# A change to a kernel

A Trainium2 kernel in raw Bass. Each change is traced through the code before it is run; then its result is given, and at the end why.

## The inputs

From the reference program:

~~~python
D_MODEL = 1024
BATCH = 1
SEQ = 256
DEPTH = 1
DEC_BATCH = 8
DEC_SEQ = 4
PAST_LEN = 2048
PAGE_SIZE = 128
D_MIX = D_MODEL
GLA_WIDTH = D_MIX // 2
GLA_HEADS = 4
GLA_DV = GLA_WIDTH // GLA_HEADS
GLA_KDIM = GLA_WIDTH // 2
GLA_DK = GLA_KDIM // GLA_HEADS
GLA_LOWRANK = 16
GLA_NORMALIZER = 16.0
HGRN_WIDTH = D_MIX - GLA_WIDTH
HGRN_EXPAND = 128
HGRN_HEADS = HGRN_WIDTH // HGRN_EXPAND
HGRN_DK = HGRN_EXPAND
HGRN_FDIM = HGRN_HEADS * HGRN_DK
HGRN_DV = HGRN_WIDTH // HGRN_HEADS
D_IN = 2 * GLA_KDIM + 2 * GLA_WIDTH + GLA_LOWRANK + 2 * HGRN_FDIM + 2 * HGRN_WIDTH
CHUNK = 64
N_EXPERTS = 32
TOP_K = 4
D_FF = D_MODEL
SWIGLU_LIMIT = 7.0
SWIGLU_ALPHA = 1.702
MOE_BLOCK = 128
PLE_DIM = 256
EPS = 1e-6
kernel_name = 'hymba_gla_hgrn2_moe_ple_step'
_drawn_inputs = setup_inputs
def setup_inputs(seed: int = 0) -> dict:
    key = jax.random.key(seed)
    ks = jax.random.split(key, 25)
    f32 = jnp.float32
    def nrm(k, shape, scale):
        return jax.random.normal(k, shape, f32) * scale
    return {
        'x_prompt': nrm(ks[0], (BATCH, SEQ, D_MODEL), 1.0),
        'x_sample': nrm(ks[1], (DEC_BATCH, DEC_SEQ, D_MODEL), 1.0),
        'p_prompt': nrm(ks[2], (DEPTH, BATCH, SEQ, PLE_DIM), 1.0),
        'p_sample': nrm(ks[3], (DEPTH, DEC_BATCH, DEC_SEQ, PLE_DIM), 1.0),
        'state_gla': nrm(ks[4], (DEPTH, DEC_BATCH, GLA_HEADS, GLA_DK, GLA_DV), 0.5),
        'state_hgrn': nrm(ks[5], (DEPTH, DEC_BATCH, HGRN_HEADS, HGRN_DK, HGRN_DV), 0.5),
        'g_mix': 1.0 + nrm(ks[6], (DEPTH, D_MODEL), 0.1),
        'w_in': nrm(ks[7], (DEPTH, D_MODEL, D_IN), D_MODEL ** -0.5),
        'w_gk2': nrm(ks[8], (DEPTH, GLA_LOWRANK, GLA_KDIM), GLA_LOWRANK ** -0.5),
        'b_gk2': nrm(ks[9], (DEPTH, GLA_KDIM), 0.1),
        'gn_gla': 1.0 + nrm(ks[10], (DEPTH, GLA_DV), 0.1),
        'lb_logits': nrm(ks[11], (DEPTH + 1, HGRN_FDIM), 0.1),
        'gn_hgrn': 1.0 + nrm(ks[12], (DEPTH, HGRN_DV), 0.1),
        'w_out': nrm(ks[13], (DEPTH, D_MIX, D_MODEL), D_MIX ** -0.5),
        'g_ffn': 1.0 + nrm(ks[14], (DEPTH, D_MODEL), 0.1),
        'w_router': nrm(ks[15], (DEPTH, D_MODEL, N_EXPERTS), D_MODEL ** -0.5),
        'b_router': nrm(ks[16], (DEPTH, N_EXPERTS), 0.01),
        'w_gu': nrm(ks[17], (DEPTH, N_EXPERTS, D_MODEL, 2 * D_FF), D_MODEL ** -0.5),
        'b_gu': nrm(ks[18], (DEPTH, N_EXPERTS, 2 * D_FF), 0.02),
        'w_dn': nrm(ks[19], (DEPTH, N_EXPERTS, D_FF, D_MODEL), D_FF ** -0.5),
        'b_dn': nrm(ks[20], (DEPTH, N_EXPERTS, D_MODEL), 0.02),
        'g_ple': 1.0 + nrm(ks[21], (DEPTH, D_MODEL), 0.1),
        'w_ple_gate': nrm(ks[22], (DEPTH, D_MODEL, D_MODEL), D_MODEL ** -0.5),
        'w_ple_proj': nrm(ks[23], (DEPTH, PLE_DIM, D_MODEL), PLE_DIM ** -0.5),
        'g_final': 1.0 + nrm(ks[24], (D_MODEL,), 0.1),
    }
def setup_inputs(seed=0):
    import zlib
    import numpy as np
    out = dict(_drawn_inputs(seed))
    spreads = {}
    factors = {'b_gu': 6.013, 'b_dn': 6.925, 'g_ple': 3.56}
    for name, (base, spread) in spreads.items():
        noise = np.random.default_rng([zlib.crc32(name.encode()), seed]).standard_normal(out[name].shape)
        drawn = base * np.exp(spread * noise) if base else spread * noise
        out[name] = __import__('jax').numpy.asarray(drawn.astype(out[name].dtype))
    for name, factor in factors.items():
        out[name] = (out[name] * factor).astype(out[name].dtype)
    return out
~~~

## The kernel

This version passes the check below. Parts that the changes do not touch are left out, as marked.

~~~python
from contextlib import ExitStack
import concourse.bass as bass
from concourse import mybir
F32 = mybir.dt.float32
I32 = mybir.dt.int32
U32 = mybir.dt.uint32
ALU = mybir.AluOpType
ACT = mybir.ActivationFunctionType
AX_X = mybir.AxisListType.X
P = 128
BANK = 512
EPS = 1e-6
SLOTS = 64
SWIGLU_LIMIT = 7.0
SWIGLU_ALPHA = 1.702
GLA_NORMALIZER = 16.0
CHUNK = 64
class Links:
    def __init__(self, eng, sem, base=0):
        self.eng, self.sem, self.base, self.n = eng, sem, base, 0
    def add(self, ins):
        self.n += 1
        ins.then_inc(self.sem, 1)
    def wait(self):
        self.eng.wait_ge(self.sem, self.base + self.n)
def build(nc, io, out):
    D = io["x_prompt"].shape[2]
    L = io["x_prompt"].shape[1]
    SB, SL = io["x_sample"].shape[:2]
    S = SB * SL
    T = L + S
    E = io["w_router"].shape[2]
    FF = io["w_dn"].shape[2]
    PLE = io["w_ple_proj"].shape[1]
    GH, GK, GV = io["state_gla"].shape[2:]
    HH, HK, HV = io["state_hgrn"].shape[2:]
    RANK = io["w_gk2"].shape[1]
    KD = D // P
    KF = FF // P
    TT = L // P
    NT = TT + 1
    NCH = L // CHUNK
    PAIRS = GH * GK // P
    HEADS = GH + HH
    KU = PAIRS + HH
    TOPK = 4
    BLOCKS = -(-T // SLOTS)
    assert GV == HV == HK == P and GK * 2 == P and L == TT * P and S == 32 and BANK >= T
    assert TT == 2 and HEADS == KD == SB == 8
    tiles = [(t * P, P) for t in range(TT)] + [(L, S)]
    G = 4
# ... lines 52 to 60 left out
    NG = len(group_cols)
    Z_Q1, Z_K1, Z_Q2, Z_F2, Z_V, Z_I2, Z_G1, Z_G2 = 0, 2, 4, 8, 12, 16, 20, 24
    NZ = NG * G
    WSLOTS = 4
    GU_UNITS, DN_UNITS = KD // 2, 2
    UNITS = GU_UNITS + DN_UNITS
    ROWS_GU, ROWS_DN = D // P // GU_UNITS, FF // P // DN_UNITS
    RUN = 2 * ROWS_GU
    UCOLS = ROWS_GU * 2 * FF
    UHALF = UCOLS // 2
    assert UCOLS == ROWS_DN * D and ROWS_GU == 2 and ROWS_DN == 4 and UHALF == 2 * FF
    with ExitStack() as ctx:
        def sb(name, shape, dt=F32):
            return ctx.enter_context(nc.sbuf_tensor(name, shape, dt))
        def sem(name):
            return ctx.enter_context(nc.semaphore(name))
        ring = sb("ring", [P, UNITS * UCOLS])
        at = [0]
        def carve(*dims):
            n = 1
            for d in dims:
                n *= d
            v = ring[:, at[0]:at[0] + n]
            at[0] += n
            if len(dims) == 1:
                return v
            names = "abcd"[:len(dims)]
            return v.rearrange("p (" + " ".join(names) + ") -> p " + " ".join(names),
                               **{k: d for k, d in zip(names, dims)})
        z = carve(NZ, T)
        decay_start = at[0]
        lam = carve(KU, T)
        cum = carve(KU, T)
        at[0] = decay_start
        kend_tok = carve(TT, KU * P)
        at[0] = decay_start + TT * 2 * KU * P
        kend_smp = carve(2, P)
        at[0] = max(at[0], decay_start + 2 * KU * T)
# ... lines 99 to 106 left out
        s_hist = carve(KU, NCH, P)
        assert at[0] <= UNITS * UCOLS
        at[0] = hist_start
        gs = carve(3, PAIRS, T)
        p_tok = carve(NT, PLE)
        assert at[0] <= hist_start + KU * NCH * P
        assert at[0] <= UNITS * UCOLS
        assert HEADS * T <= TT * 2 * KU * P and S * 4 == P
        osq = ring[:, decay_start:decay_start + HEADS * T].rearrange("p (h t) -> p h t", t=T)
        att = z[:, 0:HEADS, :]
        o_raw = z[:, Z_V:Z_V + HEADS, :]
        wst = sb("wst", [P, WSLOTS, KD, P])
        blk = wst[:].rearrange("p a b c -> p (a b c)")
        bc = KD * SLOTS
        gbuf, ubuf, sbuf, hidT, xrow, yrow = (blk[:, i * bc:(i + 1) * bc] for i in range(6))
        y2 = [blk[:, (4 + 2 * i) * bc:(6 + 2 * i) * bc] for i in range(2)]
        assert 8 * bc <= WSLOTS * KD * P and KF == KD and bc == BANK == D // 2 == FF // 2
        tok = sb("tok", [P, NT, D])
        hT = sb("hT", [P, KD, T])
        aT = sb("aT", [P, KD, T])
        acc = sb("acc", [P, KD, T])
        s0 = sb("s0", [P, 2, SB, P])
        QUAD = 4
# ... lines 130 to 142 left out
        def front_only(n):
            v = misc[:, misc_at[0]:misc_at[0] + n]
            misc_at[0] += n
            assert misc_at[0] <= UHALF
            return v
        smp = front_only(2 * P).rearrange("p (i k) -> p i k", i=2)
# ... lines 149 to 154 left out
        v_smp = tok[:, TT, 0:2 * P].rearrange("p (i v) -> p i v", i=2)
# ... lines 156 to 158 left out
        ident = sb("ident", [P, P])
        ones = sb("ones", [P, P])
# ... lines 161 to 168 left out
        eps = sb("eps", [P, 1])
        NV = 4 * KD + PAIRS + 2 * HH + 2
        vec_rows = front_only(P)[0:NV]
        vecT = sb("vecT", [P, NV])
        V_MIX, V_FFN, V_PLE, V_FIN, V_BGK = 0, KD, 2 * KD, 3 * KD, 4 * KD
        V_LB = V_BGK + PAIRS
        V_GN = V_LB + 2 * HH
# ... lines 176 to 208 left out
        ps = ctx.enter_context(nc.psum_tensor("ps", [P, 8, BANK], F32))
# ... lines 210 to 240 left out
        z_copied = sem("z_copied")
# ... lines 242 to 260 left out
        o_done = sem("o_done")
        o_copied = sem("o_copied")
        osq_ready = sem("osq_ready")
        oss_ready = sem("oss_ready")
        orinv_ready = sem("orinv_ready")
        o_ready = sem("o_ready")
# ... lines 267 to 343 left out
        block = ctx.enter_context(nc.Block())
        LOOP_G = 5
        LATE = LOOP_G * G
        Z_BANK = (0, 0, 0, 4, 0)
        SQ0 = 2
        SQ_LAST = SQ0 + KD + KD // 2
        SUM_BANK = (7, 0, 7)
        P_BANK = (0, 1, 5, 0, 1, 0, 1, 0)
        O_BANK = (2, 3, 2, 3, 2, 3, 2, 3)
        O_SUMS = (4, 0)
        XN_BANK = (2, 6, 4)
        RANK_BANK = 3
        COUNT_BANK = 7
        CB_BANK = (6, 7, 4, 5)
        LAST_BANK = (0, 6, 2, 4)
        XG_BANK = (2, 3, 6, 7)
        PAIRS_E = E // 2
        BIAS_PAIR = PAIRS_E // 2
        HALF_Q = QUAD // 2
        def u_place(k, half):
            return (4, 6, 2)[k % 3] + half
        def gathered(g, j):
            return j + 1 if g == 0 else QUAD * g + 2 + j + 1
        def sel_made(g):
            return NT + 1 + g
        CB_ALL = (PAIRS_E - 1) * (KD // 2)
        U_ALL = E * UNITS
        def wide_src(e, j):
            n = RUN * P
            return io["w_gu"][0, e, j * n:(j + 1) * n, :].rearrange("(p k) n -> p (k n)", k=RUN)
        def unit_src(e, c):
            if c < GU_UNITS:
                return wide_src(e, c // 2)[:, c % 2 * UCOLS:(c % 2 + 1) * UCOLS]
            c, n = c - GU_UNITS, ROWS_DN * P
            return io["w_dn"][0, e, c * n:(c + 1) * n, :].rearrange("(p k) n -> p (k n)", k=ROWS_DN)
        V_SLOT, H_ONCE, S_ONCE = range(UNITS, UNITS + 3)
# ... lines 380 to 384 left out
        FIRST = (3, 4, 5, H_ONCE, 0, 1, 2, V_SLOT, S_ONCE)
        LOADS = (3, 4, 5, 0, 1, 2, H_ONCE, V_SLOT, S_ONCE)
# ... lines 387 to 389 left out
        LAST_SLOT = E - 2
        ROW_BANK = [5] * (E - 1) + [2]
        ORDER = [(0, c) for c in range(GU_UNITS)]
# ... lines 393 to 396 left out
        def used(e, c):
            return nth[e, c] + 1
        def wide(u):
            e, c = ORDER[u]
            return e in WIDE and c < GU_UNITS
        WIDE = range(16, E - 1)
        pairs = [(0, 1), (2, 3), (4, 5)]
        slot_of, before, turn, sem_of = [], [], [], []
# ... lines 405 to 435 left out
        def weights(e, c, k):
            return slots[slot_of[nth[e, c]]][k]
        def wait_weights(eng, e, c):
            u = nth[e, c]
            eng.wait_ge(place_loaded[sem_of[u]], 16 * turn[u])
            if slot_of[u] == S_ONCE:
                eng.wait_ge(state_loaded[1], 16 * 2)
        def most_rows(eng):
            eng.wait_ge(cnt_ready, 1)
            return eng.value_load(cnt_i[0:1, E:E + 1], min_val=0, max_val=T)
        def overflow_blocks(eng, most, body, after=None):
            n = eng.alloc_register(f"blocks_{eng.engine.name}")
            eng.reg_mov(n, 0)
            with eng.If(most > SLOTS):
                with eng.Fori(0, E) as e:
                    c = eng.value_load(cnt_i[0:1, bass.ds(e, 1)], min_val=0, max_val=T)
                    with eng.Fori(1, BLOCKS) as j:
                        with eng.If(c > j * SLOTS):
                            body(eng.snap(n, min_val=0, max_val=E * BLOCKS), e, j)
                            eng.reg_add(n, n, 1)
                if after:
                    after(eng.snap(n, min_val=1, max_val=E * BLOCKS))
        VEC_PARTS, row = [], 0
# ... lines 459 to 462 left out
        def load_vec_rows(eng, parts):
            for name, row, n in parts:
                a = io[name]
                src = a.rearrange("(r p) -> r p", p=P) if len(a.shape) == 1 else a.rearrange("a (r p) -> (a r) p", p=P)
                eng.dma_start(vec_rows[row:row + n, :], src).then_inc(vec_loaded, 16)
        @block.sync
        def _(sp):
            cols = [(io["w_in"], c0 + j * P) for c0 in group_cols for j in range(G)]
            cols += [(io["w_out"], j * P) for j in range(WSLOTS)]
            def load_cols(i):
                w, c0 = cols[i]
                if i >= WSLOTS:
                    sp.wait_ge(z_done, i - WSLOTS + 1)
                sp.dma_start(wst[:, i % WSLOTS], w[0, :, c0:c0 + P].rearrange("(c p) n -> p c n", p=P)) \
                    .then_inc(w_loaded[i % WSLOTS], 16)
            def state_dram(gla, hgrn, u):
                if u < PAIRS:
                    return gla[0][:, 2 * u:2 * u + 2].rearrange("b h k v -> (h k) b v")
                return hgrn[0][:, u - PAIRS].rearrange("b k v -> k b v")
            def load_state(u):
                sp.dma_start(states[u], state_dram(io["state_gla"], io["state_hgrn"], u)).then_inc(state_loaded[u], 16)
            sp.dma_start(tok[:, 0, :], io["x_prompt"][0, 0:P, :]).then_inc(x0_loaded, 16)
            load_vec_rows(sp, VEC_PARTS[0:4])
            for i in range(LATE + G):
                load_cols(i)
                if i == NZ // 2:
                    for u in range(2):
                        load_state(u)
            sp.wait_ge(att_done, HEADS)
            for u in range(2, KU):
                load_state(u)
# ... lines 494 to 496 left out
            sp.dma_start(out[2][0, 0].rearrange("(u h) k v -> (h k) u v", h=2), s_hist[:, 0:PAIRS, NCH - 1, :]) \
                .then_inc(sp_stored, 16)
            sp.dma_start(out[3][0, 0].rearrange("h k v -> k h v"), s_hist[:, PAIRS:KU, NCH - 1, :]).then_inc(sp_stored, 16)
            def store_state(u):
                sp.wait_ge(su_used, u + 1 if u < PAIRS else HH + u + 1)
                sp.dma_start(state_dram(out[4], out[5], u), states[u]).then_inc(s0_stored, 16)
# ... lines 503 to 509 left out
            def load_first(u):
                (e, c), i = ORDER[u], slot_of[u]
                if i == S_ONCE:
                    sp.dma_start(slots[i][0], unit_src(e, c)[:, 0:UHALF]).then_inc(state_loaded[0], 16)
                    sp.dma_start(slots[i][1], unit_src(e, c)[:, UHALF:UCOLS]).then_inc(state_loaded[1], 16)
                else:
                    sp.dma_start(places[i], unit_src(e, c)).then_inc(place_loaded[i], 16)
            for u in range(PAIRS, KU):
                store_state(u)
            load_cols(NZ + 3)
            for i in LOADS:
                if i == 3:
                    sp.wait_ge(s0_stored, 16 * KU)
                if i == 4:
                    sp.wait_ge(o_done, HEADS)
                    sp.wait_ge(sp_stored, 16 * 2)
                    sp.dma_start(w_out_late[1], io["w_out"][0, :, 6 * P:8 * P].rearrange("(c p) n -> p c n", p=P)) \
                        .then_inc(u_loaded[V_SLOT + 1], 16)
                if i == 0:
                    sp.wait_ge(o_ready, HEADS)
                if i == H_ONCE:
                    sp.wait_ge(h_done, 4)
                if i == V_SLOT:
                    sp.wait_ge(h_done, KD)
# ... lines 534 to 537 left out
            for u in range(len(FIRST), U_ALL):
# ... lines 539 to 542 left out
                if wide(u):
                    i = slot_of[u]
                    sp.dma_start(ring[:, i * UCOLS:(i + 2) * UCOLS], wide_src(e, c // 2)).then_inc(place_loaded[sem_of[u]], 16)
                elif u == U_ALL - 1:
                    sp.dma_start(slots[slot_of[u]][0], unit_src(e, c)[:, 0:UHALF]).then_inc(place_loaded[slot_of[u]], 16)
# ... lines 548 to 550 left out
            def load_ple(c):
                sp.dma_start(pg_slots[c].rearrange("p (c n) -> p c n", c=2),
                             io["w_ple_gate"][0, 2 * c * P:(2 * c + 2) * P, :].rearrange("(c p) n -> p c n", p=P)) \
                    .then_inc(w_loaded[c], 16)
# ... lines 555 to 558 left out
            def load_block(n, e, j):
                sp.wait_ge(u_used, U_ALL)
                for c in range(KD // 2):
                    sp.wait_ge(w_loaded[c], 16 * (ple_turn[c] + 1))
                sp.wait_ge(ov_sel, n * 2 + 1)
                for c in range(UNITS):
                    sp.dma_start(places[c], unit_src(e, c)).then_inc(u_loaded[c], 16)
            def reload_ple(n):
                sp.wait_ge(ov_added, n * KD)
                for c in range(KD // 2):
                    load_ple(c)
            overflow_blocks(sp, most, load_block, reload_ple)
            def store_half(t, half):
                sp.wait_ge(out_copied[t], half + 1)
                sp.dma_start(out[0][0, t * P:(t + 1) * P, half * BANK:(half + 1) * BANK], tok[:, t, half * BANK:(half + 1) * BANK]) \
                    .then_inc(out_stored, 16)
# ... lines 575 to 645 left out
        def _(act):
# ... lines 647 to 659 left out
            def inv_rms(k):
                if k != 1:
                    act.preload_act_table_set("natural_log_exp_and_others")
                act.wait_ge(ss_ready, k + 1)
                to, src = (slice(0, E), slice(E, 2 * E)) if k == 1 else (slice(0, P), slice(0, P))
                lk.add(act.activation(lnbuf[to], ps[src, SUM_BANK[k], 0:T], ACT.Ln, bias=eps[src, 0:1], scale=1.0 / D))
                lk.wait()
                act.activation(rinv[to], lnbuf[to], ACT.Exp, scale=-0.5).then_inc(rinv_ready, 1)
            act.wait_ge(xT_copied, KD)
            for c in (0, 4):
                act.activation(squares[:, c:c + 4, :], hT[:, c:c + 4, :], ACT.Square).then_inc(sq_ready, 1)
            act.dma_start(w_rt[:], io["w_router"][0].rearrange("(c p) n -> p c n", p=P)).then_inc(small_loaded, 16)
            act.dma_start(b_rt[:], io["b_router"][0:1, :].to_broadcast([P, E])).then_inc(small_loaded, 16)
# ... lines 673 to 677 left out
            act.wait_ge(lb_ready, 1)
            act.activation(lbt[:, 1:3], lbt[:, 1:3], ACT.Exp).then_inc(lb_exp, 1)
            act.wait_ge(r1_done, 1)
            act.copy(r1T[:], ps[:, 7, 0:T]).then_inc(r1_copied, 1)
            act.wait_ge(gs_bias, 1)
            lk.add(act.activation(gs[:, 2], gs[:, 1], ACT.Exp, scale=-1.0))
            lk.wait()
            act.activation(gs[:, 2], gs[:, 2], ACT.Ln, bias=ones[:, 0:1], scale=1.0).then_inc(gs_exp, 1)
            def copy_groups(g0, g1):
                for g in range(g0, g1):
                    for j in range(G):
                        act.wait_ge(z_done, g * G + j + 1)
                        act.copy(z[:, g * G + j, :], ps[:, Z_BANK[g] + j, 0:T]).then_inc(z_copied, 1)
            act.wait_ge(z_copied, G)
            copy_groups(1, 3)
            act.wait_ge(z_copied, 3 * G)
            act.activation(e_q[:, 2:6, :], z[:, Z_Q2:Z_Q2 + G, :], ACT.Sigmoid).then_inc(sig_ready, 1)
            act.activation(e_k[:, 2:6, :], z[:, Z_F2:Z_F2 + G, :], ACT.Sigmoid).then_inc(sig_ready, 1)
            act.wait_ge(forget_ready, 1)
            act.activation(lam[:, PAIRS:KU, :], lam[:, PAIRS:KU, :], ACT.Ln).then_inc(lnf_ready, 1)
            act.wait_ge(cum_ready, 1)
            act.activation(e_b, cum, ACT.Exp).then_inc(e_ready, 1)
            act.wait_ge(d1_ready, 1)
            act.activation(e_q, lam, ACT.Exp).then_inc(e_ready, 1)
            act.activation(e_k, lam, ACT.Exp, scale=-1.0).then_inc(e_ready, 1)
            copy_groups(3, 4)
            act.wait_ge(d3_ready, 1)
            act.activation(e_end, lam, ACT.Exp).then_inc(e_ready, 1)
            copy_groups(4, 5)
            act.wait_ge(z_copied, LATE)
            act.activation(acc[:, 0:G, :], z[:, Z_I2:Z_I2 + G, :], ACT.Sigmoid).then_inc(sig_ready, 1)
            def copy_late(i, bank):
                act.wait_ge(z_done, LATE + i + 1)
                act.copy(z[:, LATE + i, :], ps[:, bank, 0:T]).then_inc(z_copied, 1)
            for i in range(G):
                copy_late(i, (6, 7, 0, 1)[i])
            act.wait_ge(z_copied, LATE + G)
            act.wait_ge(v_ready, 1)
            act.activation(acc[:, 0:G, :], z[:, Z_G1:Z_G1 + G, :], ACT.Sigmoid).then_inc(sig_ready, 1)
            def heads_rinv(i):
                act.preload_act_table_set("natural_log_exp_and_others")
                act.wait_ge(oss_ready, 4 * (i + 1))
                a = osq[:, 4 * i:4 * (i + 1), :]
                lk.add(act.activation(a, ps[:, O_SUMS[i]:O_SUMS[i] + 4, 0:T], ACT.Ln, bias=eps[:, 0:1], scale=1.0 / P))
                lk.wait()
                act.activation(a, a, ACT.Exp, scale=-0.5).then_inc(orinv_ready, 1)
            def copy_heads(*heads):
                for h in heads:
                    act.wait_ge(o_done, h + 1)
                    act.copy(o_raw[:, h, :], ps[:, O_BANK[h], 0:T]).then_inc(o_copied, 1)
                    act.activation(osq[:, h, :], ps[:, O_BANK[h], 0:T], ACT.Square).then_inc(osq_ready, 1)
            for k in range(3):
                copy_late(G + k, k % 2)
                copy_heads(2 * k, 2 * k + 1)
            heads_rinv(0)
            copy_late(G + 3, 1)
            copy_heads(6, 7)
            act.wait_ge(z_copied, NZ)
            act.activation(z[:, Z_G2:Z_G2 + G, :], z[:, Z_G2:Z_G2 + G, :], ACT.Sigmoid).then_inc(sig_ready, 1)
            heads_rinv(HEADS // 4 - 1)
            for c in range(KD):
                act.wait_ge(h_ready, c + 1)
                act.activation(squares[:, c, :], hT[:, c, :], ACT.Square).then_inc(sq_ready, 1)
            inv_rms(1)
            act.wait_ge(rc_done, 1)
            act.copy(rcol[:, 0:TT], ps[:, 0, 0:TT * P:P]).then_inc(rc_copied, 1)
            act.copy(rcol[0:S, TT:NT], ps[0:S, 0, TT * P:TT * P + 1]).then_inc(rc_copied, 1)
            act.wait_ge(rc_copied, 2)
            for t, (t0, n) in enumerate(tiles):
                act.wait_ge(xn_done, t + 1)
                act.activation(tok[0:n, t, :].rearrange("n (j k p) -> n j k p", k=RUN, p=P),
                               ps[0:n, XN_BANK[t]:XN_BANK[t] + 2, :].rearrange("p b n -> p (b n)")
                               .rearrange("n (j p k) -> n j k p", k=RUN, p=P), ACT.Copy,
                               scale=rcol[0:n, t:t + 1]).then_inc(xn_copied, 1)
                if t == 0:
                    act.wait_ge(pk_ready, 1)
                    act.activation(pk[:], pk[:], ACT.Exp).then_inc(pk_exp, 1)
            def copy_gathered(g, j):
                act.wait_ge(xg_done, gathered(g, j))
                n = HALF_Q if g == 0 else QUAD
                bank = XG_BANK[j] if g == 0 else 2
                act.copy(xsT[g % 2][:, 2 * j:2 * j + 2, 0:n, :], ps[:, bank, 0:2 * n * SLOTS].rearrange("p (c x s) -> p c x s", c=2, x=n)) \
                    .then_inc(xs_copied, 1)
            def copy_second(i):
                act.wait_ge(xg_done, QUAD + i + 1)
                act.copy(xsT[0][:, 4 * i:4 * i + 4, HALF_Q:QUAD, :], ps[:, 2, :].rearrange("p (c x s) -> p c x s", c=4, x=HALF_Q)) \
                    .then_inc(xs_copied, 1)
            def copy_rows(e):
                act.wait_ge(u_used, used(e, UNITS - 1))
                to = y2[e // 2 % 2][(e % 2) * SLOTS:(e % 2 + 1) * SLOTS]
                if e < E - 1:
                    for half in range(2):
                        act.copy(to[:, half * BANK:(half + 1) * BANK], ps[half * SLOTS:(half + 1) * SLOTS, 5, :]).then_inc(yr_copied, 1)
                else:
                    for n0 in (0, BANK // 2):
                        act.copy(to[:, n0:n0 + BANK // 2], ps[0:SLOTS, ROW_BANK[e], n0:n0 + BANK // 2]).then_inc(yr_copied, 1)
            for j in range(QUAD):
                copy_gathered(0, j)
            def copy_pp(e):
                if PP0 <= e < PP0 + KD:
                    act.wait_ge(pp_done, e - PP0 + 1)
                    act.copy(acc[:, e - PP0, :], ps[:, 4, 0:T]).then_inc(pp_copied, 1)
            for e in range(E):
                act.wait_ge(gate_ready, e + 1)
                act.activation(sbuf, gbuf, ACT.Sigmoid, scale=SWIGLU_ALPHA).then_inc(sigm_ready, 1)
                if e == 0:
                    act.wait_ge(gateT_done, 1)
                    for q in range(P // E):
                        act.copy(gateT[q * E:(q + 1) * E, :], ps[0:E, 4, 0:T]).then_inc(gateT_copied, 1)
                else:
                    copy_pp(e - 1)
                    if e < E - 1:
                        copy_rows(e - 1)
                act.wait_ge(hT_done, e + 1)
                act.copy(hidT if e < E - 1 else hid_last, ps[:, 3, :]).then_inc(hT_copied, 1)
                if e == E - 1:
                    copy_rows(e - 1)
# ... lines 795 to 862 left out
        def _(pe):
            def mm(o, lhsT, rhs, start, stop):
                return pe.matmul(o, lhsT, rhs, start=start, stop=stop, skip_group_check=True)
            def unit(h):
                return h // 2 if h < GH else h - GH + PAIRS
            def dk(i):
                return slice(i * GK, (i + 1) * GK)
            pe.wait_ge(consts_ready, 1)
            def keep_busy(bank, n):
                for i in range(n):
                    mm(ps[:, bank, BANK - P:BANK], ident[:], ident[:], True, True)
            keep_busy(KD - 1, 9)
            pe.wait_ge(x0_loaded, 16)
            def turn_x(c, t):
                t0, n = tiles[t]
                return pe.transpose(ps[:, c, t0:t0 + n], tok[0:n, t, c * P:(c + 1) * P], ident[0:n, 0:n])
# ... lines 879 to 891 left out
            def project_chunk(j, a, base=0):
                for c in range(KD):
                    if a is acc and j == 0:
                        pe.wait_ge(xg0_ready, c + 1)
                    ins = mm(ps[:, base + j, 0:T], wst[:, j, c, :], a[:, c, :], c == 0, c == KD - 1)
                ins.then_inc(z_done, 1)
# ... lines 898 to 932 left out
            def late_product(i, bank, c):
                if c == 0:
                    pe.wait_ge(w_loaded[i % G], 16 * (LOOP_G + i // G + 1))
                ins = mm(ps[:, bank, 0:T], wst[:, i % G, c, :], aT[:, c, :], c == 0, c == KD - 1)
                if c == KD - 1:
                    ins.then_inc(z_done, 1)
            def project_late(i, bank):
                for c in range(KD):
                    late_product(i, bank, c)
# ... lines 942 to 966 left out
            for u in range(PAIRS):
# ... lines 968 to 971 left out
                for i in range(2):
                    r = slice((2 * u + i) * S, (2 * u + i + 1) * S)
                    mm(ps[r, 2 * u + i, L:T], e_k[dk(i), u, L:T], qr_pad[dk(i), u, i, L:T], True, True).then_inc(att_done, 1)
            for h in range(GH, HEADS):
                b, u = h % 4, unit(h)
# ... lines 977 to 979 left out
                r = slice((h % 4) * S, (h % 4 + 1) * S)
                mm(ps[r, b, L:T], e_k[:, u, L:T], e_q[:, u, L:T], True, True).then_inc(att_done, 1)
            pe.wait_ge(z_copied, LATE + 2)
            k = 0
            for u in range(KU):
                v0 = 2 * u * P if u < PAIRS else (GH + u - PAIRS) * P
                for t in range(TT):
                    if k == 2:
                        pe.wait_ge(att_masked, HEADS)
                    if k >= 3:
                        pe.wait_ge(s_copied_u, k - 2)
# ... lines 991 to 1000 left out
                    k += 1
            def q_decayed(h):
                return qb_pad[:, unit(h), h % 2, :] if h < GH else e_b[:, unit(h), :]
            pe.wait_ge(z_copied, LATE + G)
            for i in range(2):
                for h in range(4 * i, 4 * i + 4):
                    pe.wait_ge(state_loaded[unit(h)], 16)
                if i == 1:
                    pe.wait_ge(s_ready, 1)
                for half in range(2):
                    for j in range(4):
                        h = 4 * i + j
                        ins = mm(ps[j * S:(j + 1) * S, 2 * i + half, :], q_decayed(h)[:, L:T],
                                 states[unit(h)].rearrange("p b v -> p (b v)")[:, half * BANK:(half + 1) * BANK], True, True)
                ins.then_inc(si_done, 1)
            def head_intra(h):
                b = O_BANK[h]
                r = slice((h % 4) * S, (h % 4 + 1) * S)
                for t in range(TT):
                    mm(ps[:, b, t * P:(t + 1) * P], tok[:, t, h * P:(h + 1) * P], att[:, h, t * P:(t + 1) * P], t == 0, False)
                mm(ps[:, b, L:T], v_smp[r, h // 4, :], att[r, h, L:T], False, False)
            def head_inter(h, n):
                r = dk(h % 2) if h < GH else slice(0, P)
                mm(ps[:, O_BANK[h], n * CHUNK:(n + 1) * CHUNK], s_hist[r, unit(h), n - 1, :],
                   q_decayed(h)[r, n * CHUNK:(n + 1) * CHUNK], False, False)
            def head_samples(h):
                mm(ps[:, O_BANK[h], L:T], smp[:, h // 4, :], ident[:, (h % 4) * S:(h % 4 + 1) * S], False, True).then_inc(o_done, 1)
            def state_products(half):
                for j in range(HH):
                    r = slice(j * S, (j + 1) * S)
                    ins = mm(ps[:, 4 + j, :], kend_smp[r, 1, :],
                             vmask[r, 1, half * 4:half * 4 + 4, :].rearrange("p b v -> p (b v)"), True, True)
                ins.then_inc(su_done, 1)
            def head_sums(i):
                for h in range(4 * i, 4 * i + 4):
                    pe.wait_ge(osq_ready, h + 1)
                    pe.wait_ge(o_copied, h + 1)
                    mm(ps[:, O_SUMS[i] + h % 4, 0:T], ones[:], osq[:, h, :], True, True).then_inc(oss_ready, 1)
            pe.wait_ge(s_ready, 1)
            pe.wait_ge(vm_ready, 2)
            for half in range(2):
                for h in range(GH):
                    r, k = slice(h * S, (h + 1) * S), slice((h % 2) * GK, (h % 2 + 1) * GK)
                    ins = mm(ps[k, 4 + 2 * (h // 2) + half, :], kend_smp[r, 0, k],
                             vmask[r, 0, half * 4:half * 4 + 4, :].rearrange("p b v -> p (b v)"), True, True)
            ins.then_inc(su_done, 1)
            def two_heads(h):
                for heads in [(h, h + 1)] if h < GH else [(h,), (h + 1,)]:
                    for i in heads:
                        if h:
                            pe.wait_ge(o_copied, i - 1)
                            pe.wait_ge(osq_ready, i - 1)
                        head_intra(i)
                    for n in range(1, NCH):
                        for i in heads:
                            head_inter(i, n)
                    for i in heads:
                        head_samples(i)
            pe.wait_ge(smp_ready, 1)
            project_late(4, 0)
            pe.wait_ge(smp_ready, 2)
            two_heads(0)
            project_late(5, 1)
            pe.wait_ge(su_used, PAIRS)
            state_products(0)
            two_heads(2)
            pe.wait_ge(z_copied, LATE + 5)
            project_late(6, 0)
            pe.wait_ge(su_used, PAIRS + HH)
            state_products(1)
            two_heads(4)
            pe.wait_ge(su_used, PAIRS + 2 * HH)
            head_sums(0)
            pe.wait_ge(z_copied, LATE + 6)
            project_late(7, 1)
            two_heads(6)
            pe.wait_ge(z_copied, NZ)
            head_sums(1)
            def halves(bank, lhsT, rhs0, rhs1, start, stop):
                mm(ps[0:SLOTS, bank, :], lhsT, rhs0, start, stop)
                return mm(ps[SLOTS:P, bank, :], lhsT, rhs1, start, stop)
            def stream_chunk(c):
                pe.wait_ge(sq_ready, SQ0 + c + 1)
                pe.wait_ge(xg_ready, c + 1)
                ins = mm(ps[E:2 * E, SUM_BANK[1], 0:T], ones[:, 0:E], squares[:, c, :], c == 0, c == KD - 1)
                if c == KD - 1:
                    ins.then_inc(ss_ready, 1)
                ins = mm(ps[0:E, 1, 0:T], w_rt[:, c, :], aT[:, c, :], c == 0, c == KD - 1)
                if c == KD - 1:
                    ins.then_inc(lg_done, 1)
            def out_bank(c):
                return 4 + (c if c < 4 else c % 2)
            def out_weights(c, h):
                if c < 4:
                    return wst[:, (NZ + c) % WSLOTS, h, :]
                return w_out_late[(c - 4) // 2][:, h, (c % 2) * P:(c % 2 + 1) * P]
            def project_out(c, h0, h1):
                for h in range(h0, h1):
                    if c == 0:
                        pe.wait_ge(o_ready, h + 1)
                    ins = mm(ps[:, out_bank(c), 0:T], out_weights(c, h), acc[:, h, :], h == 0, h == HEADS - 1)
                return ins
            def rows_chunk(c, t):
                t0, n = tiles[t]
                return pe.transpose(ps[0:n, XN_BANK[t] + c // 4, (c % 4) * P:(c % 4 + 1) * P], aT[:, c, t0:t0 + n], ident[:])
            pe.wait_ge(orinv_ready, 1)
            for c in range(4):
                pe.wait_ge(w_loaded[(NZ + c) % WSLOTS], 16 * (NG + 1))
                project_out(c, 0, HEADS // 2)
            pe.wait_ge(orinv_ready, 2)
            for c in range(4):
                project_out(c, HEADS // 2, HEADS).then_inc(h_done, 1)
            for c in range(4, KD):
                pe.wait_ge(u_loaded[V_SLOT + (c - 4) // 2], 16)
                pe.wait_ge(h_ready, c - 3 if c < 6 else c - 1)
                project_out(c, 0, HEADS).then_inc(h_done, 1)
                chunks = range(0 if c == 4 else c - 1, c)
                for k in chunks:
# ... lines 1119 to 1139 left out
            def add_bias():
                for b, half in ((0, 0), (1, 1), (0, 1), (1, 0)):
                    r = slice(half * SLOTS, (half + 1) * SLOTS)
                    mm(ps[r, b, :], ehot[r], bgu[r, b * BANK:(b + 1) * BANK], True, False)
# ... lines 1144 to 1184 left out
            def gather_second(i):
                pe.wait_ge(sel_ready, NT + 1)
                pe.wait_ge(xs_copied, QUAD + i)
                w = HALF_Q * SLOTS
                for c in range(4):
                    for t in range(NT):
                        ins = mm(ps[:, 2, c * w:(c + 1) * w], tok[:, t, (4 * i + c) * P:(4 * i + c + 1) * P],
                                 sel[:, t, HALF_Q:QUAD].rearrange("p x s -> p (x s)"), t == 0, t == NT - 1)
                ins.then_inc(xg_done, 1)
            def combine(p, c, bank):
                ins = mm(ps[:, bank, 0:T], y2[p % 2][:, c * P:(c + 1) * P], selT[:], True, p != BIAS_PAIR)
                if p == BIAS_PAIR:
                    if c == 2:
                        pe.wait_ge(bdn_loaded, 16 * 4)
                    r = slice(c // 2 * E, (c // 2 + 1) * E)
                    ins = mm(ps[:, bank, 0:T], b_dn[r, (c % 2) * P:(c % 2 + 1) * P], gateT[r, :], False, True)
                return ins
# ... lines 1202 to 1234 left out
            def hid_cols(k):
                return ubuf.rearrange("p (f k) -> p k f", k=ROWS_DN)[:, k, :]
            def turn_hidden(e):
                pe.wait_ge(hid_ready, e + 1)
                if e >= 2:
                    pe.wait_ge(st_copied, e // 2)
                for k in range(ROWS_DN):
                    ins = pe.transpose(ps[:, 3, k * P:(k + 1) * P], hid_cols(k), ident[:])
                ins.then_inc(hT_done, 1)
# ... lines 1244 to 1381 left out
                def final_chunk(c):
                    pe.wait_ge(fin_ready, c + 1)
                    if c == KD // 2:
                        pe.wait_ge(pg_scaled, 3)
                    for t, (t0, n) in enumerate(tiles):
                        b = (6, 2)[t] + c // 4 if t < TT else (4, 5)[c // 4]
                        ins = pe.transpose(ps[0:n, b, (c % 4) * P:(c % 4 + 1) * P], fin[:, c, t0:t0 + n], ident[:])
                    return ins
                def final_sums(c, start, stop):
                    for t, (t0, n) in enumerate(tiles):
                        ins = mm(ps[0:n, 1, t:t + 1], squares[:, c, t0:t0 + n], ones[:, 0:1], start and t == 0, stop)
                    return ins
# ... lines 1394 to 1425 left out
        def _(dve):
# ... lines 1427 to 1482 left out
            def by_chunk(a):
                return ((a[:, :, 0:L].rearrange("p u (n c) -> p u n c", c=CHUNK), NCH, CHUNK),
                        (a[:, :, L:T].rearrange("p u (n c) -> p u n c", c=SL), SB, SL))
# ... lines 1486 to 1533 left out
            for h in range(HEADS):
# ... lines 1535 to 1537 left out
                r = slice((h % 4) * S, (h % 4 + 1) * S)
                dve.copy_predicated(att[r, h, L:T], maski[r, P:P + S], ps[r, h % 4, L:T]).then_inc(att_masked, 1)
            k = 0
            for u in range(KU):
# ... lines 1542 to 1555 left out
            for i in range(2):
# ... lines 1557 to 1560 left out
                lk.wait()
                dve.tensor_reduce(smp[:, i, :], smp_tmp.rearrange("p b v -> p v b"), AX_X, ALU.add).then_inc(smp_ready, 1)
                dve.wait_ge(smp_ready, i + 1)
            def decay_state(u):
                st = states[u]
                lk.add(dve.tensor_tensor(st, st, dec[:, u, NCH:NCH + SB].unsqueeze(2).to_broadcast([P, SB, P]), ALU.mult))
            def head_norm(h):
                dve.wait_ge(orinv_ready, h // 4 + 1)
                gn = vecT[:, V_GN + (h >= GH):V_GN + (h >= GH) + 1]
                lk.add(dve.scalar_tensor_tensor(o_raw[:, h, :], o_raw[:, h, :], gn, osq[:, h, :], ALU.mult, ALU.mult))
                lk.wait()
                dve.tensor_tensor(acc[:, h, :], o_raw[:, h, :], z[:, Z_G1 + h, :], ALU.mult).then_inc(o_ready, 1)
            for u in range(PAIRS):
                decay_state(u)
                lk.wait()
                dve.wait_ge(su_done, 1)
                src = ps[:, 4 + 2 * u:6 + 2 * u, :].rearrange("p b (s v) -> p (b s) v", v=P)
                dve.tensor_tensor(states[u], states[u], src, ALU.add).then_inc(su_used, 1)
            for u in range(PAIRS, KU):
                decay_state(u)
# ... lines 1581 to 1584 left out
                    st = states[PAIRS + j][:, half * 4:half * 4 + 4, :]
                    dve.tensor_tensor(st, st, ps[:, 4 + j, :].rearrange("p (s v) -> p s v", v=P), ALU.add).then_inc(su_used, 1)
                if half == 0:
                    dve.wait_ge(sig_ready, 4)
                    g1 = z[:, Z_G1:Z_G1 + GH, :]
                    lk.add(dve.tensor_tensor(g1, g1, acc[:, 0:GH, :], ALU.mult))
                    lk.wait()
            for h in range(HEADS // 2):
                head_norm(h)
            dve.wait_ge(sig_ready, 5)
            for h in range(HEADS // 2, HEADS):
                head_norm(h)
            dve.wait_ge(o_ready, HEADS)
            def seed(e):
                dve.wait_ge(gate_ready, e)
                dve.wait_ge(up_ready, 2 * e - 1)
                for b in range(2):
                    dve.stream_shuffle(ps[:, b, :], bgu[:, b * BANK:(b + 1) * BANK], [e] * 32).then_inc(bias_ready, 1)
            lk.add(dve.tensor_tensor(pick[:], ident[:, 0:E], ident[:, SLOTS:SLOTS + E], ALU.add))
            lk.wait()
            dve.tensor_copy(ehot[:], pick[:, 0:1].to_broadcast([P, SLOTS])).then_inc(bias_ready, 1)
            dve.wait_ge(bgu_loaded, 16 * 4)
            dve.wait_ge(rows_zeroed, 1)
            for c in range(KD):
                dve.wait_ge(h_done, c + 1)
                dve.tensor_tensor(hT[:, c, :], hT[:, c, :], ps[:, 4 + (c if c < 4 else c % 2), 0:T], ALU.add).then_inc(h_ready, 1)
                dve.wait_ge(h_ready, c + 1)
                dve.tensor_scalar(aT[:, c, :], hT[:, c, :], vecT[:, V_FFN + c:V_FFN + c + 1], None, ALU.mult).then_inc(xg_ready, 1)
            dve.wait_ge(lg_done, 1)
            dve.tensor_copy(lgs, ps[0:E, 1, 0:T]).then_inc(lgs_ready, 1)
# ... lines 1615 to 1668 left out
            def select(g):
                dve.tensor_tensor(sel[:], iota1[:, 0:SLOTS].unsqueeze(1).unsqueeze(1).to_broadcast([P, NT, QUAD, SLOTS]),
                                  rankp[:, :, g * QUAD:(g + 1) * QUAD].unsqueeze(3).to_broadcast([P, NT, QUAD, SLOTS]),
                                  ALU.is_equal).then_inc(sel_ready, 1)
            def add_half(p, half):
                k = 4 * p + 2 * half
                if k:
                    dve.wait_ge(rows_added, k)
                dve.wait_ge(cb_done, k + 1)
                a = hT[:, 4 * half + 2:4 * half + 4, :]
                dve.tensor_tensor(a, a, ps[:, CB_BANK[2]:CB_BANK[2] + 2, 0:T], ALU.add).then_inc(rows_added, 1)
                dve.wait_ge(cb_done, k + 2)
                a = hT[:, 4 * half:4 * half + 2, :]
                dve.tensor_tensor(a, a, ps[:, CB_BANK[0]:CB_BANK[0] + 2, 0:T], ALU.add).then_inc(rows_added, 1)
# ... lines 1683 to 1762 left out
                def finish(c):
                    dve.wait_ge(pg_sig, c + 1)
                    lk.add(dve.tensor_tensor(pgt[:, c % 2], pgt[:, c % 2], acc[:, c, :], ALU.mult))
                    lk.wait()
                    dve.tensor_tensor(hT[:, c, :], hT[:, c, :], pgt[:, c % 2], ALU.add).then_inc(h3_ready, 1)
                    dve.wait_ge(h3_ready, c + 1)
                    if c == KD - 1:
                        dve.tensor_tensor(squares[:, c, :], hT[:, c, :], hT[:, c, :], ALU.mult).then_inc(sq_ready, 1)
                    dve.tensor_scalar(fin[:, c, :], hT[:, c, :], vecT[:, V_FIN + c:V_FIN + c + 1], None, ALU.mult) \
                        .then_inc(fin_ready, 1)
                def add_square(c):
                    dve.wait_ge(sq_ready, SQ_LAST + c + 1)
                    if c > 1:
                        dve.wait_ge(sq_summed, c + 1)
                    dve.tensor_tensor(squares[:, 0, :], squares[:, 0, :], squares[:, c, :], ALU.add).then_inc(sq_summed, 1)
# ... lines 1778 to 1797 left out
_INS = ["x_prompt", "x_sample", "p_prompt", "p_sample", "state_gla", "state_hgrn", "g_mix", "w_in", "w_gk2", "b_gk2",
        "gn_gla", "lb_logits", "gn_hgrn", "w_out", "g_ffn", "w_router", "b_router", "w_gu", "b_gu", "w_dn", "b_dn",
        "g_ple", "w_ple_gate", "w_ple_proj", "g_final"]
def kernel(**inputs):
# ... lines 1802 to 1806 left out
    for name in _INS:
        a = np.ascontiguousarray(inputs[name])
        arrays[f"in_{name}"] = a
        io[name] = nc.dram_tensor(f"in_{name}", a.shape, mybir.dt.from_np(a.dtype), kind="ExternalInput").ap()
# ... lines 1811 to 1813 left out
    out = [nc.dram_tensor(f"out_{i}", tuple(s), F32, kind="ExternalOutput").ap() for i, s in enumerate(shapes)]
# ... lines 1815 to 1818 left out
~~~

## The check

Each version is built for the chip and then run in the instruction-level simulator with its race detector on. The run must end, and the outputs must be finite and agree with the reference within bounds. A version can fail by a data race, a semaphore race, a deadlock, NaN or inf, wrong values, a read of memory that it has not written, or a refusal by the build. The simulator fills memory that was never written with NaN and refuses most reads of bytes that still belong to an earlier tile. The race detector takes semaphore waits and drains, with what follows from them, as order. Queue order serves between TensorE's matmuls and transposes, except in the row-tile case below; on another engine it does not order a compute instruction's write after an earlier compute instruction's read, whatever the distance. It also counts as data races, when nothing orders them, two engines on one PSUM bank and 32-partition quadrant, reads included; two matmuls from different row tiles of one tiling mode into one bank and quadrant; and two Pool instructions in which different Q7 cores both read or both write the same 16 partitions, the cores being counted from each operand's start partition. A wait on an engine's compute instruction covers its earlier compute instructions. Most reads of SBUF or PSUM bytes last written under another tensor's name are refused, padding included.

## Change 1, to the kernel above

~~~diff
--- before.py
+++ after.py
@@ -113,6 +113,8 @@
         assert at[0] <= UNITS * UCOLS
         assert HEADS * T <= TT * 2 * KU * P and S * 4 == P
         osq = ring[:, decay_start:decay_start + HEADS * T].rearrange("p (h t) -> p h t", t=T)
+        assert (HEADS + 2) * T <= TT * 2 * KU * P
+        osum = ring[:, decay_start + HEADS * T:decay_start + (HEADS + 2) * T].rearrange("p (k t) -> p k t", t=T)
         att = z[:, 0:HEADS, :]
         o_raw = z[:, Z_V:Z_V + HEADS, :]
         wst = sb("wst", [P, WSLOTS, KD, P])
@@ -350,7 +352,8 @@
         SUM_BANK = (7, 0, 7)
         P_BANK = (0, 1, 5, 0, 1, 0, 1, 0)
         O_BANK = (2, 3, 2, 3, 2, 3, 2, 3)
-        O_SUMS = (4, 0)
+        O_SUMS = (4, 6)
+        SMP_BANK = 1
         XN_BANK = (2, 6, 4)
         RANK_BANK = 3
         COUNT_BANK = 7
@@ -715,26 +718,37 @@
             act.wait_ge(v_ready, 1)
             act.activation(acc[:, 0:G, :], z[:, Z_G1:Z_G1 + G, :], ACT.Sigmoid).then_inc(sig_ready, 1)
             def heads_rinv(i):
-                act.preload_act_table_set("natural_log_exp_and_others")
                 act.wait_ge(oss_ready, 4 * (i + 1))
-                a = osq[:, 4 * i:4 * (i + 1), :]
-                lk.add(act.activation(a, ps[:, O_SUMS[i]:O_SUMS[i] + 4, 0:T], ACT.Ln, bias=eps[:, 0:1], scale=1.0 / P))
+                lk.add(act.activation(osum, ps[:, O_SUMS[i]:O_SUMS[i] + 2, 0:T], ACT.Ln, bias=eps[:, 0:1], scale=1.0 / P))
                 lk.wait()
-                act.activation(a, a, ACT.Exp, scale=-0.5).then_inc(orinv_ready, 1)
+                for odd in range(2):
+                    src = osum[odd * 64:(odd + 1) * 64]
+                    for half in range(2):
+                        ins = act.activation(osq[half * 64:(half + 1) * 64, 4 * i + odd:4 * (i + 1):2, :], src, ACT.Exp, scale=-0.5)
+                ins.then_inc(orinv_ready, 1)
             def copy_heads(*heads):
                 for h in heads:
                     act.wait_ge(o_done, h + 1)
-                    act.copy(o_raw[:, h, :], ps[:, O_BANK[h], 0:T]).then_inc(o_copied, 1)
-                    act.activation(osq[:, h, :], ps[:, O_BANK[h], 0:T], ACT.Square).then_inc(osq_ready, 1)
+                    act.copy(o_raw[:, h, 0:L], ps[:, O_BANK[h], 0:L]).then_inc(o_copied, 1)
+                    act.activation(osq[:, h, 0:L], ps[:, O_BANK[h], 0:L], ACT.Square).then_inc(osq_ready, 1)
+            def copy_samples(i):
+                src = ps[:, SMP_BANK, i * P:(i + 1) * P].rearrange("p (h s) -> p h s", s=S)
+                act.copy(o_raw[:, 4 * i:4 * (i + 1), L:T], src).then_inc(o_copied, 1)
+                act.activation(osq[:, 4 * i:4 * (i + 1), L:T], src, ACT.Square).then_inc(osq_ready, 1)
             for k in range(3):
-                copy_late(G + k, k % 2)
+                copy_late(G + k, 0)
                 copy_heads(2 * k, 2 * k + 1)
+                if k == 1:
+                    copy_samples(0)
+            act.preload_act_table_set("natural_log_exp_and_others")
             heads_rinv(0)
-            copy_late(G + 3, 1)
+            copy_late(G + 3, 0)
             copy_heads(6, 7)
+            copy_samples(1)
+            heads_rinv(HEADS // 4 - 1)
             act.wait_ge(z_copied, NZ)
             act.activation(z[:, Z_G2:Z_G2 + G, :], z[:, Z_G2:Z_G2 + G, :], ACT.Sigmoid).then_inc(sig_ready, 1)
-            heads_rinv(HEADS // 4 - 1)
+            act.preload_act_table_set("natural_log_exp_and_others")
             for c in range(KD):
                 act.wait_ge(h_ready, c + 1)
                 act.activation(squares[:, c, :], hT[:, c, :], ACT.Square).then_inc(sq_ready, 1)
@@ -1018,13 +1032,15 @@
                 r = slice((h % 4) * S, (h % 4 + 1) * S)
                 for t in range(TT):
                     mm(ps[:, b, t * P:(t + 1) * P], tok[:, t, h * P:(h + 1) * P], att[:, h, t * P:(t + 1) * P], t == 0, False)
-                mm(ps[:, b, L:T], v_smp[r, h // 4, :], att[r, h, L:T], False, False)
+                mm(ps[:, SMP_BANK, h * S:(h + 1) * S], v_smp[r, h // 4, :], att[r, h, L:T], False, h % 4 == 3)
             def head_inter(h, n):
                 r = dk(h % 2) if h < GH else slice(0, P)
-                mm(ps[:, O_BANK[h], n * CHUNK:(n + 1) * CHUNK], s_hist[r, unit(h), n - 1, :],
-                   q_decayed(h)[r, n * CHUNK:(n + 1) * CHUNK], False, False)
-            def head_samples(h):
-                mm(ps[:, O_BANK[h], L:T], smp[:, h // 4, :], ident[:, (h % 4) * S:(h % 4 + 1) * S], False, True).then_inc(o_done, 1)
+                ins = mm(ps[:, O_BANK[h], n * CHUNK:(n + 1) * CHUNK], s_hist[r, unit(h), n - 1, :],
+                         q_decayed(h)[r, n * CHUNK:(n + 1) * CHUNK], False, n == NCH - 1)
+                if n == NCH - 1:
+                    ins.then_inc(o_done, 1)
+            def turn_samples(i):
+                mm(ps[:, SMP_BANK, i * P:(i + 1) * P], smp[:, i, :], ident[:], True, False)
             def state_products(half):
                 for j in range(HH):
                     r = slice(j * S, (j + 1) * S)
@@ -1033,9 +1049,9 @@
                 ins.then_inc(su_done, 1)
             def head_sums(i):
                 for h in range(4 * i, 4 * i + 4):
-                    pe.wait_ge(osq_ready, h + 1)
-                    pe.wait_ge(o_copied, h + 1)
-                    mm(ps[:, O_SUMS[i] + h % 4, 0:T], ones[:], osq[:, h, :], True, True).then_inc(oss_ready, 1)
+                    pe.wait_ge(osq_ready, 5 * (i + 1))
+                    r = slice(h % 2 * 64, (h % 2 + 1) * 64)
+                    mm(ps[r, O_SUMS[i] + h % 4 // 2, 0:T], ones[:, 0:64], osq[:, h, :], True, True).then_inc(oss_ready, 1)
             pe.wait_ge(s_ready, 1)
             pe.wait_ge(vm_ready, 2)
             for half in range(2):
@@ -1048,31 +1064,34 @@
                 for heads in [(h, h + 1)] if h < GH else [(h,), (h + 1,)]:
                     for i in heads:
                         if h:
-                            pe.wait_ge(o_copied, i - 1)
-                            pe.wait_ge(osq_ready, i - 1)
+                            pe.wait_ge(o_copied, i - 1 if i < 6 else i)
+                            pe.wait_ge(osq_ready, i - 1 if i < 6 else i)
                         head_intra(i)
                     for n in range(1, NCH):
                         for i in heads:
                             head_inter(i, n)
-                    for i in heads:
-                        head_samples(i)
             pe.wait_ge(smp_ready, 1)
             project_late(4, 0)
             pe.wait_ge(smp_ready, 2)
+            turn_samples(0)
             two_heads(0)
-            project_late(5, 1)
+            pe.wait_ge(z_copied, LATE + 5)
+            project_late(5, 0)
             pe.wait_ge(su_used, PAIRS)
             state_products(0)
             two_heads(2)
-            pe.wait_ge(z_copied, LATE + 5)
+            pe.wait_ge(z_copied, LATE + 6)
             project_late(6, 0)
             pe.wait_ge(su_used, PAIRS + HH)
             state_products(1)
+            pe.wait_ge(o_copied, 5)
+            pe.wait_ge(osq_ready, 5)
+            turn_samples(1)
             two_heads(4)
             pe.wait_ge(su_used, PAIRS + 2 * HH)
             head_sums(0)
-            pe.wait_ge(z_copied, LATE + 6)
-            project_late(7, 1)
+            pe.wait_ge(z_copied, LATE + 7)
+            project_late(7, 0)
             two_heads(6)
             pe.wait_ge(z_copied, NZ)
             head_sums(1)
@@ -1591,9 +1610,13 @@
                     lk.wait()
             for h in range(HEADS // 2):
                 head_norm(h)
+            dve.wait_ge(orinv_ready, 2)
+            for h in range(HEADS // 2, HEADS):
+                lk.add(dve.scalar_tensor_tensor(o_raw[:, h, :], o_raw[:, h, :], vecT[:, V_GN + 1:V_GN + 2], osq[:, h, :], ALU.mult, ALU.mult))
+            lk.wait()
             dve.wait_ge(sig_ready, 5)
             for h in range(HEADS // 2, HEADS):
-                head_norm(h)
+                dve.tensor_tensor(acc[:, h, :], o_raw[:, h, :], z[:, Z_G1 + h, :], ALU.mult).then_inc(o_ready, 1)
             dve.wait_ge(o_ready, HEADS)
             def seed(e):
                 dve.wait_ge(gate_ready, e)
~~~

### Trace

**Step 1, hunks.**
- Allocation: `osum`, a new view of `ring` at `decay_start + 2304` to `+2880`, shape [128, 2, 288].
- Constants: `O_SUMS` from (4, 0) to (4, 6); `SMP_BANK = 1`.
- ACT: `heads_rinv` reads two banks instead of four, goes through `osum`, and spreads to `osq` with four Exp. `copy_heads` covers columns 0:256. New `copy_samples` adds to `o_copied` and `osq_ready`. Late copies `G` to `G + 3` all use bank 0. `heads_rinv(1)` moves ahead of the last Sigmoid.
- PE: samples of all heads gather in bank 1 (`turn_samples`, `head_intra`), `o_done` moves to the last `head_inter`, and `head_sums` writes 64-partition halves of two banks. `two_heads` waits and the `z_copied` waits are renumbered.
- DVE: heads 4 to 7 are normalised after `orinv_ready` 2, and the gate multiply comes after `sig_ready` 5.

**Step 2, osum space and order.** T=288, HEADS=8, KU=6, P=128. (8+2)·288 = 2880 against 2·2·6·128 = 3072, so the assert holds and `kend_smp` at +3072 is not touched. The bytes lie in old `cum`, part of the same tensor `ring`. Their first new write is the Ln after `oss_ready` 4, far downstream of `d3_ready` and the head products. Lines 99 to 106 are left out. Can the second Ln overwrite `osum` while the first call's Exp instructions read it? ACT queue order does not settle that. But the Ln waits `oss_ready` 8, whose PE matmuls wait `osq_ready` 10, given by the Square in `copy_samples(1)`, later on ACT than those Exps. A wait on it covers them, so this pair is ordered.

**Step 3, heads_rinv indices.** `head_sums(0)`: h=0 writes partitions 0:64 of bank 4, h=1 64:128 of bank 4, h=2 0:64 of bank 5, h=3 64:128 of bank 5. Ones as weights make every row the full sum. Exp with odd=1 reads `osum[64:128]` and writes heads 1 and 3 (`1:4:2`) on each half, with k matching h%4//2. Shapes are [64, 2, 288] on both sides. Partition-shifted ACT output already appears in `gateT` copies. The two column halves occupy different quadrants, so each start clears only its own. Values are right.

**Step 4, counters.** `o_copied` on ACT: heads 0 to 3 give 1 to 4, samples 0 give 5, heads 4 to 7 give 6 to 9, samples 1 give 10. PE: head 2 waits 1, head 3 waits 2, head 4 waits 3 (head 2, bank 2), head 5 waits 4, head 6 waits 6 (head 4), head 7 waits 7 (head 5). All are the right bank predecessors. `turn_samples(1)` waits 5 on both semaphores, so bank 1 is not written during `copy_samples(0)`. `o_done` still reaches 8 once per head; its instruction follows the head's sample matmul.

**Step 5, late projections.** Index 24 goes to bank 0 and `z_copied` becomes 25 after it. `project_late(5,0)` waits 25, (6,0) waits 26, (7,0) waits 27. ACT copies each before the heads that follow, so no cycle appears. ACT reaches `heads_rinv(0)` after `osq_ready` 7, and `head_sums(0)` needs only 5. `heads_rinv(1)` comes after `z_copied` 28 is produced, so `head_sums(1)` can go. DVE then gets `orinv_ready` 2 before `sig_ready` 5, in the order ACT gives them.

**Step 6, bank 1 accumulation.** `turn_samples(0)` starts columns 0:128, product `smp.T @ ident`; sample matmuls then add at `h * S`, which equals i·128 + (h%4)·32. Bits stay set. Bank 1's previous reader, the DVE sample reduction, is behind `smp_ready` 1. The sample matmuls have K=32 at rows 0, 32, 64, 96, and all write bank 1 on every quadrant. Is that a row-tile clash? Between heads 0 and 1 stand two K=128 matmuls of `head_intra(1)`, covering every row. Queue order from a full-array matmul plausibly chains the pair, but the Trainium skill does not say that an intervening mode does. This stays a possible fault, not a certain one.

**Step 7, who uses banks 6 and 7 after head_sums(1).** `O_SUMS[1]` was 0, read as banks 0 to 3; now it is 6, so `heads_rinv(1)` runs `act.activation(osum, ps[:, 6:8, 0:T], ACT.Ln, ...)` on ACT after `oss_ready` 8. PE, right after `head_sums(1)`:
`pe.wait_ge(orinv_ready, 1)`, then for c in 0..3 `project_out(c, 0, HEADS // 2)`.
`out_bank(c)` is 4 + c: c=0 bank 4, c=1 bank 5, c=2 bank 6, c=3 bank 7. The first matmul of c=2 has start True and overwrites `ps[:, 6, 0:288]`; c=3 does so to bank 7.

Does a wait there cover the second Ln? `orinv_ready` 1 is given by the Exp of `heads_rinv(0)`, earlier on ACT. For c=0, `o_ready` 1 to 4 come from `head_norm(0..3)` on DVE, which need only `orinv_ready` 1. For c=2, `w_loaded[2]` at 16·8 follows `load_cols(30)`, gated by `z_done` 27; `load_cols(31)` is gated by `z_done` 28 and precedes SP's own `o_done` wait. Neither follows the Ln. Some SP lines around them are left out, but SP's printed waits on `o_done` and `o_ready` come later than `load_cols(NZ + 3)`.

`orinv_ready` 2 is waited only after all four first halves.

**Step 8, following it.** After `oss_ready` 8 both sides are free: ACT reads banks 6 and 7 on 128 partitions, while PE runs eight matmuls into banks 4 and 5 and then writes banks 6 and 7. No semaphore joins the Ln to those writes. Banks 4 and 5 are safe, since their Ln is before `orinv_ready` 1. The old second sums were in banks 0 to 3, outside 4 to 7, so the early first half was legal before. The pair is a read and a write of the same bytes and a bank-and-quadrant conflict; the Trainium skill's PSUM page asks for a semaphore guard by bank and quadrant.

**Step 9, rest.** In DVE, four `lk.add` then one `lk.wait` precede the multiply, and `osq` of heads 4 to 7 is covered by `orinv_ready` 2. `aT`, `hT` and later waits are unaffected.

**Step 10, weighing.** The unordered pair in step 7 exists on every schedule by the printed waits. The row-tile question in step 6 is of the same kind but only possible. No deadlock or bad value was found before it. The forecast is a data race on PSUM banks 6 and 7 between ACT's second Ln and the output projection's first halves.

Verdict before the run: it fails with a data race (chance of passing: 7 in 100).

### Result

The version failed with a data race.

~~~text
PsumBankConflict: PSUM bank conflict (core 0): PE WRITE(ps) and the earlier PE WRITE(ps) both use PSUM bank 1, partitions 0-31, and nothing orders them: the earlier instruction is PE instruction #382 and engine PE is only synchronized with PE instructions through #362. PSUM collision: two Tensor Engine matmuls from different row tiles (stationary operands at SBUF partitions 0 and 32, tiling mode 32x128) write the same PSUM bank quadrant (partitions 0-127 and 0-127) without ordering. The PE array runs different row tiles of one tiling mode concurrently; on trn2 this is NRT error 1004 (PSUM_COLLISION) at 4 or more fp32 columns per matmul and silently wrong sums at 1-2 columns.
Prior Instruction I-1867 :  PE Matmult out=[dt.float32@ps_set+512:[[4096, 128], [1, 32]]] in=[dt.float32@ring_set+256:[[24576, 32], [1, 32]], dt.float32@tok_set+2048:[[3072, 32], [1, 128]]] start_tensor_calc=False stop_tensor_calc=False tile_size=(32, 128) tile_position=(0, 0) 
Current Instruction I-1870 :  PE Matmult out=[dt.float32@ps_set+544:[[4096, 128], [1, 32]]] in=[dt.float32@ring_set+786976:[[24576, 32], [1, 32]], dt.float32@tok_set+100352:[[3072, 32], [1, 128]]] start_tensor_calc=False stop_tensor_calc=False tile_size=(32, 128) tile_position=(32, 0) 
~~~

## Trying a fix

Step 6 raised this: I-1867 and I-1870 are the sample matmuls of heads 0 and 1, rows 0 and 32, bank 1. A wait on `o_done` must separate successive heads' samples, since full-array matmuls between do not. Step 7's race needs `O_SUMS[1]` outside banks 4 to 7.

~~~diff
--- before.py
+++ after.py
@@ -353,5 +353,5 @@
         P_BANK = (0, 1, 5, 0, 1, 0, 1, 0)
         O_BANK = (2, 3, 2, 3, 2, 3, 2, 3)
-        O_SUMS = (4, 6)
+        O_SUMS = (4, 0)
         SMP_BANK = 1
         XN_BANK = (2, 6, 4)
@@ -1030,9 +1030,14 @@
             def head_intra(h):
                 b = O_BANK[h]
-                r = slice((h % 4) * S, (h % 4 + 1) * S)
                 for t in range(TT):
                     mm(ps[:, b, t * P:(t + 1) * P], tok[:, t, h * P:(h + 1) * P], att[:, h, t * P:(t + 1) * P], t == 0, False)
+            def head_own_samples(h):
+                if h:
+                    pe.wait_ge(o_done, h)
+                r = slice((h % 4) * S, (h % 4 + 1) * S)
                 mm(ps[:, SMP_BANK, h * S:(h + 1) * S], v_smp[r, h // 4, :], att[r, h, L:T], False, h % 4 == 3)
             def head_inter(h, n):
+                if n == NCH - 1:
+                    head_own_samples(h)
                 r = dk(h % 2) if h < GH else slice(0, P)
                 ins = mm(ps[:, O_BANK[h], n * CHUNK:(n + 1) * CHUNK], s_hist[r, unit(h), n - 1, :],
~~~

Each sample matmul now follows the previous head's `o_done`, whose instruction comes after that head's sample, and still precedes its own `o_done`, so counts and `copy_samples` hold. Banks 0 and 1 are free for the second sums after `z_copied` 28 and `osq_ready` 10, and the projection's first halves avoid them. PE waits only on its own issued work, so no cycle arises. Left-out lines or a third hidden fault remain the risk; passing is likely. Chance of passing: 84 in 100.

The patched version passed the check.

The run confirms, in the simulator and not on a chip, that no reported conflict remains; `O_SUMS` was not tested alone. The patch cures the row-tile fault. The waits at heads 2 and 4 add no order, since earlier `o_copied` waits cover them. At the others PE gives up issuing straight on. "must separate" and "needs" are too strong: a sample product over all 128 rows, with zeros outside the head's own, would serve in place of the waits on `o_done`, and a wait on `orinv_ready` 2 before c = 2 in place of the new `O_SUMS`.

## Why change 1 failed

The deciding rule is in the message and in the Trainium skill's PSUM page: different row tiles of one tiling mode may not write one bank and quadrant unsynchronised. By the check, queue order does not serve between them. Before the change, `O_BANK` gave neighbouring heads different banks, and reuse two heads later waited for the copies. The page measures the chip's error for such pairs; harm with full-array matmuls between them is unclear.

The trace in hindsight. The verdict was right, but by a different cause: step 7 decided it, while the reported pair stands in step 6, which had both matmuls and the two between them right.

Step 6 is false at "plausibly chains the pair": the detector still held the earlier write unordered. "a possible fault, not a certain one" falls too, as the pair was reported, and step 10's ranking of it goes with it.

Step 7's pair, the second Ln on banks 6 and 7 against `project_out` for c = 2 and 3, follows from the printed waits, but no run reported it. The patched version does not have it: `O_SUMS = (4, 0)` puts those sums in banks 0 and 1, outside 4 to 7. Step 7 leaned partly on left-out SP lines.

To carry over. When a change gathers matmuls with stationary operands at different start partitions into one PSUM bank and quadrant, in one tiling mode, look for a semaphore wait or a drain between each pair that really covers the earlier one; full-array matmuls in between did not count as order here.
